# A change to a kernel

A Trainium2 kernel in raw Bass for eight cores. Each change is traced through the code before it is run; then its result is given, and at the end why.

## The inputs

From the reference program:

~~~python
D_MODEL = 1024
BATCH = 8
SEQ = 2048
DEPTH = 2
DEC_BATCH = 128
DEC_SEQ = 1
PAST_LEN = 16384
PAGE_SIZE = 128
N_MIXERS = 2
N_CONV_LAYERS = (DEPTH + 1) // 2
N_GMLP_LAYERS = DEPTH // 2
CONV_WIDTH = 31
CONV_CTX = CONV_WIDTH - 1
GMLP_CHUNK = 128
GMLP_WIDTH = 2 * D_MODEL
GMLP_GROUPS = 8
GMLP_GROUP_DIM = GMLP_WIDTH // GMLP_GROUPS
D_FF = -(-8 * D_MODEL // (3 * 256)) * 256
EPS = 1e-6
kernel_name = "hybrid_conformer_conv_chunk_gmlp_adaln_step"
def setup_inputs(seed: int = 0) -> dict:
    key = jax.random.key(seed)
    ks = iter(jax.random.split(key, 40))
    f32 = jnp.float32
    nrm = lambda shape, s: jax.random.normal(next(ks), shape, f32) * s
    gain = lambda shape: 1.0 + nrm(shape, 0.02)
    D, E, F, C, G = D_MODEL, GMLP_WIDTH, D_FF, GMLP_CHUNK, GMLP_GROUPS
    NA, NB = N_CONV_LAYERS, N_GMLP_LAYERS
    return {
        "x_prompt": nrm((BATCH, SEQ, D), 1.0),
        "x_sample": nrm((DEC_BATCH, DEC_SEQ, D), 1.0),
        "c_prompt": nrm((BATCH, D), 1.0),
        "c_sample": nrm((DEC_BATCH, D), 1.0),
        "state_conv": nrm((NA, DEC_BATCH, CONV_CTX, D), 0.5),
        "w_ada": nrm((DEPTH, D, 6 * D), 0.5 * D ** -0.5),
        "b_ada": nrm((DEPTH, 6 * D), 0.02),
        "norm_mix_g": gain((DEPTH, D)),
        "norm_ffn_g": gain((DEPTH, D)),
        "final_norm_g": gain((D,)),
        "conv_w_pw1": nrm((NA, D, 2 * D), D ** -0.5),
        "conv_b_pw1": nrm((NA, 2 * D), 0.02),
        "conv_w_dw": nrm((NA, CONV_WIDTH, D), CONV_WIDTH ** -0.5),
        "conv_b_dw": nrm((NA, D), 0.02),
        "conv_ln_g": gain((NA, D)),
        "conv_ln_b": nrm((NA, D), 0.02),
        "conv_w_pw2": nrm((NA, D, D), D ** -0.5),
        "conv_b_pw2": nrm((NA, D), 0.02),
        "gmlp_w_in": nrm((NB, D, 2 * E), D ** -0.5),
        "gmlp_b_in": nrm((NB, 2 * E), 0.02),
        "gmlp_ln_g": gain((NB, E)),
        "gmlp_ln_b": nrm((NB, E), 0.02),
        "gmlp_w_s": nrm((NB, G, C, C), C ** -0.5),
        "gmlp_b_s": gain((NB, G, C)),
        "gmlp_w_out": nrm((NB, E, D), E ** -0.5),
        "gmlp_b_out": nrm((NB, D), 0.02),
        "ffn_w_gate": nrm((DEPTH, D, F), D ** -0.5),
        "ffn_w_up": nrm((DEPTH, D, F), D ** -0.5),
        "ffn_w_down": nrm((DEPTH, F, D), F ** -0.5),
    }
~~~

## The kernel

This version passes the check below. Parts that the changes do not touch are left out, as marked.

~~~python
import contextlib
import numpy as np
import concourse.bass as bass
import concourse.mybir as mybir
from concourse.bass_utils import run_bass_kernel_spmd
F32 = mybir.dt.float32
BF16 = mybir.dt.bfloat16
I32 = mybir.dt.int32
AF = mybir.ActivationFunctionType
ALU = mybir.AluOpType
AX = mybir.AxisListType
NCORES = 8
D = 1024
KC = 8
SEQ = 2048
NT = 512
NTI = 4
NS = 16
E = 2048
EC = 16
FF = 2816
FCH = 22
CW = 31
CTX = 30
EPS = 1e-6
SLOT = 4096
NSLOT = 6
UNIT_CHUNKS = (4, 4, 4, 2, 4, 4)
NU = len(UNIT_CHUNKS)
PP_LAYOUT = [('nmg0', 8), ('nmg1', 8), ('nfg0', 8), ('nfg1', 8), ('fng', 8), ('bada0', 48), ('bada1', 48),
# ... lines 31 to 33 left out
PP_OFF = {}
# ... lines 35 to 38 left out
NPP = _o
NX = NS
SUBS = ((0, 0, 248, NX), (0, 248, 264, 0), (1, 0, NT, 0), (2, 0, NT, 0), (3, 0, NT, 0))
NSUB = len(SUBS)
LASTSUB = (1, 2, 3, 4)
def width(sub):
    return SUBS[sub][2] + SUBS[sub][3]
class Count:
    def __init__(self, known):
        self.sem = None
        self.n = 0
        self.known = known
        self.seen = {}
    def did(self, *key):
        self.n += 1
        self.seen[key] = self.n
        return self.sem, 1
    def landed(self, *key):
        self.n += 16
        self.seen[key] = self.n
        return self.sem, 16
    def mark(self, *key):
        self.seen[key] = self.n
    def at(self, *key):
        assert not self.known or key in self.known, key
        return self.sem, self.known.get(key, 1)
    def all(self):
        return self.sem, max(self.known.values(), default=1)
class Lane:
    def __init__(self, engine):
        self.engine = engine
        self.past = {}
    def wait_ge(self, sem, value):
        if self.past.get(sem.name, 0) < value:
            self.past[sem.name] = value
            self.engine.wait_ge(sem, value)
NORMS = {}
# ... lines 76 to 79 left out
    NORMS['g', _t] = dict(l=1, half=1, dst=33.5 if _t % 2 == 0 else 0, rs=71.5, tm=(73.5,), chunks=True)
    NORMS['h', _t] = dict(l=1, half=2, dst=(8, 33.5, 16.25, 24.25)[_t], rs=71.5, tm=(73.5,), chunks=False)
def weight_plan():
    def unit(l, u):
        return [('g', l, u), ('u', l, u), ('d', l, u)]
    p = [('ada', 0, j, h) for j in (1, 0) for h in (0, 1)] + [('pw1', h) for h in range(4)]
    p += [('ada', 0, j, h) for j in (2, 3, 4, 5) for h in (0, 1)]
    p += [('pw2', 0), ('pw2', 1)]
    a1 = [('ada', 1, j, h) for j in range(6) for h in (0, 1)]
    p += unit(0, 0) + a1[0:2] + unit(0, 1)
    for u in range(1, 5):
        p += a1[2 * u:2 * u + 2] + unit(0, u + 1)
    p += [('wv', h) for h in range(4)] + [('wu', 0, h) for h in range(4)]
    for t in range(NTI):
        if t:
            p += [('wu', t, h) for h in range(4)]
        if t == 0:
            p += a1[10:12]
        wo = [('wo', t, h) for h in range(4)]
        p += wo + unit(1, 0) if t == 2 else wo
    for u in range(1, NU):
        p += unit(1, u)
    return p
class Background:
    def __init__(self):
        self.q = []
    def add(self, tag, gen):
        self.q.append((tag, gen))
    def step(self, n=1):
        for _ in range(n):
            while self.q:
                if next(self.q[0][1], self) is self:
                    self.q.pop(0)
                    continue
                break
    def finish(self, tag):
        while any(t == tag for t, _ in self.q):
            for _ in self.q[0][1]:
                pass
            self.q.pop(0)
def stages():
    out = []
    emit = out.append
    bank_n = [0, 0]
    kept = set()
    bg = Background()
    def bank():
        while True:
            b = bank_n[0] % 8
            bank_n[0] += 1
            if b not in kept:
                return b
# ... lines 132 to 134 left out
    def pump(n=99):
        while plan and slots and n:
            n -= 1
            k, old = slots.pop(0)
            key = plan.pop(0)
            where[key] = k
            emit(('load', key, k, old))
    def free(key):
        emit(('free', key))
        slots.append((where[key], key))
        pump()
    def steps(g, n):
        for _ in range(n):
            next(g, None)
    def norm(nid):
        lag = len(NORMS[nid]['tm'])
        for a in (0, 4):
            emit(('nsq', nid, a))
            yield
        yield
        if nid in (('g', 1), ('h', 1), ('h', 2), ('h', 3)):
            yield
            yield
        emit(('nsum', nid, bank()))
        yield
        emit(('nrs', nid))
        yield
        for c in range(KC):
            if c >= lag:
                emit(('nfin', nid, c - lag))
            emit(('nst', nid, c))
            yield
        for c in range(KC - lag, KC):
            emit(('nfin', nid, c))
# ... lines 169 to 181 left out
    def sample_norm(nid):
        emit(('snsq', nid))
        yield
        yield
        emit(('sn', nid, bank()))
        yield
    def ada(l, j, h, b=None):
        emit(('ada', l, j, h, bank() if b is None else b))
        free(('ada', l, j, h))
        emit(('adat', l, j, h))
    def ffn_tile(l, u, sub, hid, place, tick):
        n = UNIT_CHUNKS[u]
        for hc in range(n):
            emit(('gu', l, u, sub, hc, bank(), bank(), hid, place))
            tick()
            if (l, u, sub, hc) == (1, NU - 1, NSUB - 1, 1):
                bg.step(1)
        if u == NU - 1 and sub == NSUB - 1:
            free(('g', l, u))
            free(('u', l, u))
            if l == 1:
                bg.finish(('fin', NTI - 2))
                emit(('lstart',))
                for h, m0 in ((0, 0), (0, 4), (1, 0)):
                    emit(('ldn', h, m0, [bank() for _ in range(4)], hid))
                emit(('lsum', 0, bank()))
                emit(('lrs', 0))
                emit(('ldn', 1, 4, [bank() for _ in range(4)], hid))
                emit(('lout', 0))
                emit(('lsum', 1, bank()))
                emit(('lrs', 1))
                emit(('lout', 1))
                return
        for m0 in (0, 4):
            banks = [bank() for _ in range(4)]
            emit(('dn', l, u, sub, m0, banks, hid))
            for mi in range(4):
                emit(('dnx', l, u, sub, m0 + mi, banks[mi], hid))
                if mi % 2 == 1:
                    tick()
    def ffn_phase(l, before=None, halves=(), last=None, done=()):
        it = 0
        for u in range(NU):
            if before is not None:
                before(u)
            lastu = u == NU - 1
            for sub in range(NSUB):
                t = SUBS[sub][0]
                if u == 0 and sub not in done:
                    bg.finish(('f' if l == 0 else 'h', t))
                if lastu and sub > 1 and last is not None:
                    last(t - 1)
                if u > 0 or sub not in done:
                    ffn_tile(l, u, sub, it % 2, 1, lambda: bg.step(1 if sub < 2 else 2))
                it += 1
                if t in (1, 2) and 2 * u + t - 1 < len(halves):
                    ada(*halves[2 * u + t - 1])
            for k in ('d',) if lastu else ('g', 'u', 'd'):
                free((k, l, u))
        if last is not None and l == 0:
            last(NTI - 1)
    def z_tile(t):
        for j in range(KC):
            emit(('z', t, j, bank(), bank()))
            yield
    un = [0]
    def taps(p):
        emit(('u', p, un[0] % 4))
        un[0] += 1
# ... lines 251 to 265 left out
    def ln_half(h):
        emit(('ln', h))
        kept.clear()
        yield
        def silu(c):
            emit(('silu', h, c))
            if c == 3:
                emit(('back', h, 0))
        for c in range(KC):
            emit(('lnc', h, c))
            if c > 0:
                silu(c - 1)
            yield
        silu(KC - 1)
        yield
    def finish_half(h):
        emit(('back', h, 1))
        emit(('again', h))
    def e_tile(t):
        for m in range(KC):
            emit(('e', t, m, bank()))
            yield
# ... lines 288 to 320 left out
    for _ in n0:
        pass
    halves = [(0, j, h) for j in (2, 3, 4, 5) for h in (0, 1)]
# ... lines 324 to 333 left out
    c0 = dw_half(0)
# ... lines 335 to 354 left out
    for _ in c0:
# ... lines 356 to 358 left out
    c1 = dw_half(1)
# ... lines 360 to 366 left out
    for _ in ln0:
        pass
    finish_half(0)
    steps(c1, 4)
    for h in range(4):
        free(('pw1', h))
    steps(c1, 4)
    emit(('csp',))
    e0, e1 = e_tile(0), e_tile(1)
    for k in range(4):
# ... lines 377 to 382 left out
                pass
    f0, f1 = norm(('f', 0)), norm(('f', 1))
    for k in range(4):
        steps(e1, (3, 3, 2, 0)[k])
        if k == 3:
            steps(f1, 1)
        steps(c1, 1)
        steps(f0, 4)
    for _ in c1:
        pass
    for _ in f0:
        pass
    steps(f1, 1)
    ln1 = ln_half(1)
    steps(ln1, 1)
    steps(f1, 3)
    ticks = [0]
    def tick():
        steps(f1, 1)
        if ticks[0] in (3, 5, 7, 8, 9, 11, 12, 13, 14):
            steps(ln1, 1)
        ticks[0] += 1
    ffn_tile(0, 0, 0, 0, 0, tick)
    ffn_tile(0, 0, 1, 1, 0, tick)
    for _ in ln1:
        pass
    finish_half(1)
    emit(('cssc',))
    ffn_tile(0, 0, 2, 0, 0, lambda: None)
    f2, f3 = norm(('f', 2)), norm(('f', 3))
    e2 = e_tile(2)
    steps(e2, 5)
    steps(f2, 1)
    for _ in e2:
        pass
    steps(f2, 1)
    e3 = e_tile(3)
    for n in (0, 3, 3, 3, 3, 0, 0, 0):
        steps(e3, 1)
        steps(f2, n)
# ... lines 423 to 427 left out
    def before(u):
        if 1 <= u <= 3:
            emit(('gset', u - 1, bank(), bank()) if u == 3 else ('gset', u - 1))
    def last0(t):
        if t in (0, 1):
            bg.add(('g', t), norm(('g', t)))
    ffn_phase(0, before, [(1, j, h) for j in range(5) for h in (0, 1)], last0, (0, 1, 2))
    bg.finish(('g', 0))
    def bank4():
        g = bank_n[1] % 2
        bank_n[1] += 1
        return 4 * g
    def v_tile(t):
        for q in range(4):
            emit(('v', t, q, bank4()))
            if t == 1 and q in (1, 2):
                ada(1, 5, q - 1, (bank_n[1] % 2) * 4 + 3)
# ... lines 445 to 476 left out
    def o_tile(t):
        ob = [bank(), bank()]
        if t == NTI - 1:
            for m in range(2):
                emit(('oa', t, m, ob[m]))
        for m in range(KC):
            emit(('o', t, m, ob[m] if m < 2 else bank()))
            if t == 0 and m % 2 == 1:
                emit(('so', m // 2, bank()))
            if m % 2 == 1:
                free(('wo', t, m // 2))
            bg.step(2 if t < NTI - 1 else 1)
    for _ in sample_norm('g'):
# ... lines 490 to 512 left out
    def last1(t):
        if t == 1:
            emit(('sfsq',))
            emit(('sfin', bank()))
        bg.add(('fin', t), final(t))
    ffn_phase(1, last=last1)
    return out
def build_program():
    first = lay_program(None)[1]
    return lay_program(first)[0]
def lay_program(known):
    nc = bass.Bass("TRN2", target_bir_lowering=False)
    def din(name, shape):
        return nc.dram_tensor(name, list(shape), F32, kind="ExternalInput").ap()
    def dout(name, shape):
        return nc.dram_tensor(name, list(shape), F32, kind="ExternalOutput").ap()
    def scratch(name, shape):
        return nc.dram_tensor(name, list(shape), BF16, kind="Internal").ap()
# ... lines 531 to 557 left out
    SCR = {(n, h): scratch("scr_%s%d" % (n, h), [128, 4096]) for n in ('wu', 'wo') for h in range(4)}
    def sb(name, shape, dt=F32):
        return nc.alloc_sbuf_tensor(name, list(shape), dt)
    X = sb("X", [128, KC, SEQ])
    XS = sb("XS", [128, KC, NS])[:, :, :]
    PP = sb("PP", [128, NPP])
    ONES = sb("ONESB", [128, 128], BF16)[:, :]
    CS = sb("CS", [128, KC, 1 + NS], BF16)[:, :, :]
    MOD = sb("MOD0", [128, 6, KC, 1 + NS])
    DER = sb("DER0", [128, 3, KC, 1 + NS])
    ZS = sb("ZS", [128, KC, NS])[:, :, :]
    VF = sb("VFs", [128, EC, NS])[:, :, :]
    ST2 = sb("ST2", [128, 3 * NS])
    HB1 = sb("HB1", [128, 8])
    ZL = sb("ZL", [128, KC, 32])
    WORK = (nc.sbuf_base + 31) // 32 * 32
    WEND = nc.sbuf_usable_end // 32 * 32
    TEMP = WEND - WORK - NSLOT * SLOT * 2
    PS = nc.alloc_psum_tensor("PS", [128, 8, 512], F32)
    made = {}
    def at(name, kb, shape, dt=F32):
        lo = int(kb * 1024)
        size = int(np.prod(shape[1:])) * (4 if dt == F32 else 2)
        assert lo % 32 == 0 and lo + size <= TEMP, (name, kb)
        if (name, lo) not in made:
            v = nc.alloc_sbuf_tensor_at("%s_%d" % (name, len(made)), list(shape), dt, offset=WORK + lo)
            made[name, lo] = v[tuple(slice(None) for _ in shape)]
        return made[name, lo]
    WNAME = {'ada': 'Wada', 'pw1': 'Wpw1', 'pw2': 'Wpw2', 'g': 'Wg', 'u': 'Wu', 'd': 'Wd', 'wv': 'Wv', 'wu': 'Wgu',
# ... lines 587 to 600 left out
    ORDER = stages()
    W = {}
    SLOT_OF = {}
    for st in ORDER:
# ... lines 605 to 610 left out
    def ppc(name, c):
        o, w = PP_OFF[name]
        return PP[:, o + c:o + c + 1]
    def ppv(name):
        o, w = PP_OFF[name]
        return PP[:, o:o + w]
    def xc(t, c):
        return X[:, c, t * NT:(t + 1) * NT]
    def x3(t, a=0, b=KC):
        return X[:, a:b, t * NT:(t + 1) * NT]
    def modcol(j, c):
        return MOD[:, j, c, 0:1]
    def mods(j):
        return MOD[:, j, :, 1:1 + NS]
    def dercol(j, c):
        return DER[:, j, c, 0:1]
    def ders(j):
        return DER[:, j, :, 1:1 + NS]
    o_w = PP_OFF['wdw'][0]
    WDW = PP[:, o_w:o_w + 248].rearrange("p (c k) -> p c k", c=KC)
    CIN = at("CIN", 62.5, [128, KC, 1 + NS])
    SG = at("SG", 16, [128, NT])
    ZT = at("ZT", 20, [128, 4, KC, 136], BF16)
    ZR = [at("ZR", kb, [128, 2, 4, KC, 136], BF16) for kb in (28.5, 45.5)]
    U = [at("U", 62.5 + 2.25 * i, [128, 9, 32, 4], BF16) for i in range(4)]
    YB = [at("YB", 71.5 + 2 * i, [128, NT], BF16) for i in range(2)]
    YQ = [at("YQ", 72.5 + 2 * i, [128, NT], BF16) for i in range(2)]
    WK = at("WK", 75.5, [128, 32, 9, 4], BF16)
    DE = at("DE", 77.75, [128, 32, 4], BF16)
    OQ = at("OQ", 78, [128, 128], BF16)
    CTXF = at("CTXF", 45.5, [128, KC, NS, CTX])
    SA = at("SA", 18, [128, 2 * KC, NS])
    YS = at("YS", 19, [128, KC, NS])
    HBS = at("HBS", 19.5, [128, KC, NS], BF16)
    BBS = at("BBS", 19.75, [128, KC, NS], BF16)
    BBR = [at("BBR", kb, [128, 4, KC, 256], BF16) for kb in (28.5, 45.5)]
    BBC = [[at("BBC", kb + 8 * k, [128, 4, 4, 256], BF16) for k in range(2)] for kb in (0, 28.5)]
    LN = [[at("LN", kb, [128, 256]) for kb in kbs] for kbs in ((78.25, 79.25, 80.25), (82.5, 83.5, 78.5))]
    TT = [at("TT", 78.5 + 2 * i, [128, NT]) for i in range(2)]
    TTS = at("TTS", 82.5, [128, KC, NS])
    HID = [[at("HID", kb, [128, 4, NT], BF16) for kb in kbs] for kbs in ((62.5, 66.5), (41.5, 45.5))]
    SGT = [[at("SGT", kb, [128, NT]) for kb in kbs] for kbs in ((70.5, 72.5), (49.5, 51.5))]
    SGS = [at("SGS", kb, [128, KC, NS]) for kb in (61.5, 32.5)]
    R = at("R", 57.5, [128, EC, 128])
    ROW = R[0:2, :, :].rearrange("p c t -> p (c t)")
    WT = at("WT", 65.5, [128, 8, 128], BF16)
    BVHL = at("BVHL", 67.5, [128, E], BF16)
    TRILB = at("TRILB", 75.5, [128, 128], BF16)
    VS = [at("V", kb, [128, E]) for kb in (8, 49.5)]
    VNB = at("VNB", 16.25, [128, 4, E], BF16)
    UMS = at("UMS", 32.5, [128, EC, NS], BF16)
    VBS = at("VBS", 84.25, [128, EC, NS], BF16)
    STT = [at("ST", 33.25 + 0.125 * i, [128, 32]) for i in range(2)]
    UM = at("UM", 41.5, [128, EC, NT], BF16)
    UF = [at("Uf", 75.5 + 2 * i, [128, NT]) for i in range(2)]
    MX = [at("MX", 79.5 + 2 * i, [128, NT]) for i in range(2)]
    FRS = at("fRS", 53.5, [128, NT])
    FSQ = at("fSQ", 57.5, [128, KC, NT], BF16)
    FRH = at("fRH", 53.5, [128, 2, NT // 2])
    FSH = at("fSH", 57.5, [128, 2, KC, NT // 2], BF16)
    def norm_out(nid):
        if nid in (('f', 0), ('h', 0)):
            return hf0(nid[0])[:, :, NX:NX + NT]
        return at("H" + nid[0], NORMS[nid]['dst'], [128, KC, NT], BF16)
    def hf0(half):
        return at("H" + half, NORMS[half, 0]['dst'], [128, KC, NX + NT], BF16)
    def norm_rs(nid):
        return at("RS" + nid[0], NORMS[nid]['rs'], [128, NT])
    def norm_tm(nid, c):
        tm = NORMS[nid]['tm']
        return at("TM" + nid[0], tm[c % len(tm)], [128, NT])
    SNORM = {'c': (HBS, ST2[:, 0:NS], SA[:, 0:KC, :], 0, 0),
# ... lines 683 to 687 left out
    HS = SNORM['g'][0]
    def vbuf(t, q):
        return VS[q % 2 if t == 0 else 0]
    def hf(l, sub):
        t, c0, n, ns = SUBS[sub]
        half = 'f' if l == 0 else 'h'
        if t:
            return norm_out((half, t))
        return hf0(half)[:, :, NX + c0 - ns:NX + c0 + n]
# ... lines 697 to 705 left out
    C = {n: Count((known or {}).get(n, {})) for n in names}
    PE, ACT, DVE, POOL = C['pe_done'], C['act_done'], C['dve_done'], C['pool_done']
    SLOTS = [C['slot%d' % k] for k in range(NSLOT)]
    def weights(key):
        return SLOTS[SLOT_OF[key]].at(key)
    def x_there(nid, c):
        l, t = nid
        if l == 'c':
            return C['x%d' % (c // 4)].at() if t == 0 else C['x%d' % (t + 1)].at()
        if l == 'f':
            return DVE.at('e', t, c)
        if l == 'g':
            return DVE.at('dnx', 0, NU - 1, LASTSUB[t], c)
        return DVE.at('o', t, c)
    def tensor(pe):
        empty = {}
        def fill(b, who):
            for w in empty.get(b, ()):
                pe.wait_ge(*w)
            empty[b] = who
        def group(out, pairs, start=True, stop=True):
            n = len(pairs)
            for i, (a, m) in enumerate(pairs):
                ins = pe.engine.matmul(out, lhsT=a, rhs=m, start=(start and i == 0), stop=(stop and i == n - 1))
            return ins
        for st in ORDER:
# ... lines 732 to 744 left out
            elif k == 'nsum':
                _, nid, b = st
                H = norm_out(nid)
# ... lines 748 to 756 left out
            elif k == 'z':
                _, t, j, bg, bv = st
                H = norm_out(('c', t))
# ... lines 760 to 829 left out
                    ins = group(PS[:, b, m * NS:(m + 1) * NS], [(w[:, kc, o:o + 128], BBS[:, kc, :]) for kc in range(KC)])
                ins.then_inc(*PE.did('se'))
            elif k == 'gu':
                _, l, u, sub, hc, b1, b2, hid, place = st
                H, n = hf(l, sub), width(sub)
                wg, wu = W['g', l, u], W['u', l, u]
                cols = slice(hc * 128, (hc + 1) * 128)
                half = 'f' if l == 0 else 'h'
                pe.wait_ge(*weights(('g', l, u)))
                fill(b1, [ACT.at('sg', l, u, sub, hc)])
                pe.wait_ge(*ACT.at('nfin', (half, SUBS[sub][0]), KC - 1))
                if SUBS[sub][3]:
                    pe.wait_ge(*DVE.at('sn', half))
                group(PS[:, b1, 0:n], [(wg[:, kc, cols], H[:, kc, :]) for kc in range(KC)]).then_inc(*PE.did('g', l, u, sub, hc))
                pe.wait_ge(*weights(('u', l, u)))
                fill(b2, [DVE.at('hid', l, u, sub, hc)])
                group(PS[:, b2, 0:n], [(wu[:, kc, cols], H[:, kc, :]) for kc in range(KC)]).then_inc(*PE.did('u', l, u, sub, hc))
            elif k == 'dn':
                _, l, u, sub, m0, banks, hid = st
                n, w = UNIT_CHUNKS[u], width(sub)
                wd, hd = W['d', l, u], HID[0 if (l, u) == (0, 0) and sub < 3 else 1][hid]
                pe.wait_ge(*weights(('d', l, u)))
                for mi in range(4):
                    m = m0 + mi
                    fill(banks[mi], [DVE.at('dnx', l, u, sub, m)])
                    pe.wait_ge(*DVE.at('hid', l, u, sub, n - 2))
                    group(PS[:, banks[mi], 0:w], [(wd[:, hc, m * 128:(m + 1) * 128], hd[:, hc, 0:w]) for hc in range(n - 1)],
                          stop=False)
            elif k == 'dnx':
                _, l, u, sub, m, b, hid = st
                n, w = UNIT_CHUNKS[u], width(sub)
                wd, hd = W['d', l, u], HID[0 if (l, u) == (0, 0) and sub < 3 else 1][hid]
                pe.wait_ge(*DVE.at('hid', l, u, sub, n - 1))
                group(PS[:, b, 0:w], [(wd[:, n - 1, m * 128:(m + 1) * 128], hd[:, n - 1, 0:w])],
                      start=False).then_inc(*PE.did('dnx', l, u, sub, m))
            elif k == 'gset' and st[1] == 2:
                for hb in range(2):
# ... lines 867 to 872 left out
            elif k == 'v':
                _, t, q, b0 = st
                H = norm_out(('g', t))
# ... lines 876 to 904 left out
            elif k == 'ug':
                _, t, c, b = st
                H = norm_out(('g', t))
# ... lines 908 to 980 left out
    def scalar(act):
        a = act.engine
        def root(rs, ps, key, scale):
            a.activation(out=rs, in_=ps, func=AF.Ln, bias=EPS, scale=scale).then_inc(*ACT.did(*key))
            act.wait_ge(*ACT.at(*key))
            return a.activation(out=rs, in_=rs, func=AF.Exp, scale=-0.5)
        for st in ORDER:
# ... lines 988 to 991 left out
            elif k == 'nsq':
# ... lines 993 to 1008 left out
                H = norm_out(nid)
                a.activation(out=H[:, c:c + 4, :], in_=x3(nid[1], c, c + 4), func=AF.Square).then_inc(*ACT.did('nsq', nid, c))
            elif k == 'nrs':
                nid = st[1]
                act.wait_ge(*PE.at('nsum', nid))
                if nid[1] > 0 and nid[0] != 'f':
                    act.wait_ge(*DVE.at('nst', (nid[0], nid[1] - 1), KC - 1))
                elif nid[0] == 'g':
                    act.wait_ge(*DVE.at('hid', 0, 0, 2, 3))
                elif nid[0] == 'h':
                    act.wait_ge(*DVE.at('sn', 'h'))
                elif nid == ('f', 1):
# ... lines 1021 to 1122 left out
                act.wait_ge(*PE.at('sln'))
                a.activation(out=BBS, in_=YS, func=AF.Silu).then_inc(*ACT.did('sln', 'silu'))
            elif k == 'gu':
                _, l, u, sub, hc, b1, b2, hid, place = st
                n = width(sub)
                act.wait_ge(*PE.at('g', l, u, sub, hc))
                if hc > 1:
                    act.wait_ge(*DVE.at('hid', l, u, sub, hc - 2))
                elif (l, u, sub) == (0, 0, 0):
                    act.wait_ge(*PE.at('st', 1, 15))
                elif (l, u, sub) == (0, 0, 3):
                    act.wait_ge(*C['bin2'].at())
                    act.wait_ge(*C['bin3'].at())
                elif (l, u, sub) == (1, 0, 0):
                    act.wait_ge(*PE.at('o', 3, KC - 1))
                else:
                    pu, ps = (u, sub - 1) if sub else (u - 1, NSUB - 1)
                    act.wait_ge(*DVE.at('hid', l, pu, ps, UNIT_CHUNKS[pu] - 2 + hc))
                a.activation(out=SGT[place][hc % 2][:, 0:n], in_=PS[:, b1, 0:n], func=AF.Silu).then_inc(*ACT.did('sg', l, u, sub, hc))
            elif k == 'v':
                _, t, q, b0 = st
# ... lines 1144 to 1215 left out
    def vector(dve):
        v = dve.engine
        def tt(out, in0, in1, op):
            return v.tensor_tensor(out=out, in0=in0, in1=in1, op=op)
        def ts(out, in0, s1, op0, s2=None, op1=None):
            if s2 is None:
                return v.tensor_scalar(out=out, in0=in0, scalar1=s1, scalar2=None, op0=op0)
            return v.tensor_scalar(out=out, in0=in0, scalar1=s1, scalar2=s2, op0=op0, op1=op1)
        def stt(out, in0, s, in1, op0, op1):
            return v.scalar_tensor_tensor(out=out, in0=in0, scalar=s, in1=in1, op0=op0, op1=op1)
        def step(ins, *key):
            ins.then_inc(*DVE.did(*key))
            dve.wait_ge(*DVE.at(*key))
        def wide(ap, n):
            return ap.unsqueeze(2).broadcast_to([128, n, NS])
        def deep(ap, n):
            return ap.unsqueeze(1).broadcast_to([128, n, NS])
        for st in ORDER:
# ... lines 1234 to 1392 left out
                step(tt(TTS, TTS, ders(1), ALU.add), 'se', 1)
                tt(XS, XS, TTS, ALU.add).then_inc(*DVE.did('se'))
            elif k == 'gu':
                _, l, u, sub, hc, b1, b2, hid, place = st
                n = width(sub)
                dve.wait_ge(*ACT.at('sg', l, u, sub, hc))
                dve.wait_ge(*PE.at('u', l, u, sub, hc))
                if hc == 0:
                    if hid_user[l, u, sub] is not None:
                        dve.wait_ge(*PE.at(*hid_user[l, u, sub]))
                    elif (l, u, sub) == (0, 0, 3):
                        dve.wait_ge(*C['bin2'].at())
                        dve.wait_ge(*C['bin3'].at())
                tt(HID[place][hid][:, hc, 0:n], SGT[place][hc % 2][:, 0:n], PS[:, b2, 0:n], ALU.mult).then_inc(*DVE.did('hid', l, u, sub, hc))
            elif k == 'dnx':
                _, l, u, sub, m, b, hid = st
                t, c0, n, ns = SUBS[sub]
                dve.wait_ge(*PE.at('dnx', l, u, sub, m))
                dve.wait_ge(*DVE.at('mod', l, 5, 1))
                dve.wait_ge(*(DVE.at('dnx', l, u - 1, sub, m) if u else DVE.at('e' if l == 0 else 'o', t, m)))
                if u == 0:
                    dve.wait_ge(*ACT.at('nsq', ('f' if l == 0 else 'h', t), 4))
                x, gs = xc(t, m)[:, c0:c0 + n], SGS[0 if (l, u) == (0, 0) else 1]
                ins = stt(x, PS[:, b, ns:ns + n], modcol(5, m), x, ALU.mult, ALU.add)
                if ns:
                    ins.then_inc(*DVE.did('dnp', l, u, sub, m))
# ... lines 1419 to 1424 left out
                if ns and m == KC - 1:
                    dve.wait_ge(*DVE.at('dnx', l, u, sub, m))
                    if u == 0:
                        dve.wait_ge(*ACT.at('snsq', 'f' if l == 0 else 'h'))
                    tt(XS, XS, gs, ALU.add).then_inc(*DVE.did('xs', l, u))
            elif k == 'gset':
                if st[1] == 0:
                    dve.wait_ge(*PE.at('dnx', 0, 0, 2, KC - 1))
                    v.memset(BVHL, 0.0).then_inc(*DVE.did('bv0'))
                elif st[1] == 1:
                    dve.wait_ge(*C['wst'].at())
# ... lines 1436 to 1542 left out
    def gpsimd(pool):
        g = pool.engine
        going = []
        def turn():
            if len(going) >= 3:
                pool.wait_ge(*going[-3])
        def begun(c, *key):
            going.append(c.at(*key))
        for st in ORDER:
# ... lines 1552 to 1560 left out
            elif k == 'load':
# ... lines 1562 to 1566 left out
                if old is not None:
                    pool.wait_ge(*PE.at('free', old))
                    if old[0] in ('wu', 'wo') and old[1] == 0:
                        pool.wait_ge(*C['keep%d' % ((0 if old[0] == 'wu' else 4) + old[2])].at())
                if key == ('g', 0, 0):
                    pool.wait_ge(*C['bin0'].at())
                    pool.wait_ge(*C['bin1'].at())
                turn()
                g.dma_start(out=W[key].rearrange("p a b -> p (a b)"), in_=src).then_inc(*SLOTS[slot].landed(key))
# ... lines 1576 to 1586 left out
            elif k == 'ln' and st[1]:
# ... lines 1588 to 1590 left out
                for c in range(KC):
                    y = X[:, c, h * 1024:(h + 1) * 1024].rearrange("p (b s) -> p b s", b=4)
                    pool.wait_ge(*ACT.at('yq', h, 2 * c + 1))
                    g.tensor_tensor(out=y, in0=y, in1=mean.unsqueeze(1).broadcast_to([128, 4, 256]),
                                    op=ALU.subtract).then_inc(*POOL.did('lnm', h, c))
            elif k == 'gset' and st[1] == 0:
                pool.wait_ge(*PE.at('dnx', 0, 0, 2, KC - 1))
                turn()
                g.dma_start(out=WT, in_=wsT_d[:, :, :]).then_inc(*C['wst'].landed())
                begun(C['wst'])
                pool.wait_ge(*ACT.at('nfin', ('f', 3), KC - 1))
                turn()
                g.dma_start(out=TRILB, in_=tril_d[:, :]).then_inc(*C['tril'].landed())
# ... lines 1604 to 1608 left out
    def sync(sp):
        s = sp.engine
        for st in ORDER:
# ... lines 1612 to 1636 left out
            elif k == 'back':
# ... lines 1638 to 1642 left out
                else:
                    sp.wait_ge(*C['bin0'].at())
                    sp.wait_ge(*C['bin1'].at())
                    sp.wait_ge(*ACT.at('nfin', ('f', 0), KC - 1))
                for b4 in range(4):
                    s.dma_start(out=BBC[h][half][32 * b4:32 * b4 + 32].rearrange("i q c s -> i q (c s)"),
                                in_=BBR[h][:, b4, 4 * half:4 * half + 4, :].rearrange("p c s -> p (c s)")
                                ).then_inc(*C['bin%d' % i].landed())
# ... lines 1651 to 1659 left out
            elif k == 'cssc':
                s.dma_start(out=cssc_d[:, :, :], in_=sc_d[:, 1:CTX, :]).then_inc(*C['cssc'].landed())
            elif k == 'gset' and st[1] < 2:
                if st[1] == 0:
                    sp.wait_ge(*PE.at('dnx', 0, 0, 2, KC - 1))
                    sp.wait_ge(*DVE.at('xs', 0, 0))
                    sp.wait_ge(*C['bin2'].at())
                    sp.wait_ge(*C['bin3'].at())
                    s.dma_start(out=ROW, in_=rw_d[0:2, 0:E]).then_inc(*C['row'].landed())
                else:
# ... lines 1670 to 1703 left out
    held = {}
    for st in ORDER:
# ... lines 1706 to 1717 left out
            sg_user[st[1], st[2]] = held.get('sg')
            held['sg'] = st[0:3]
        elif st[0] == 'gu' and st[4] == 0:
            l, u, t, hid, place = st[1], st[2], st[3], st[7], st[8]
            hid_user[l, u, t] = held.get((place, hid))
            held[place, hid] = ('dnx', l, u, t, KC - 1)
    with contextlib.ExitStack() as es:
        for n in names:
            C[n].sem = es.enter_context(nc.semaphore(n))
        block = es.enter_context(nc.Block())
        @block.tensor
        def _(e):
            tensor(Lane(e))
        @block.scalar
        def _(e):
            scalar(Lane(e))
        @block.vector
        def _(e):
            vector(Lane(e))
        @block.gpsimd
        def _(e):
            gpsimd(Lane(e))
        @block.sync
        def _(e):
            sync(Lane(e))
    return nc, {n: C[n].seen for n in names}
_NC_CACHE = {}
PERM = np.arange(128).reshape(32, 4).T.reshape(-1)
ORDER = (np.arange(NTI)[:, None] * NT + np.arange(NT).reshape(128, 4).T.reshape(1, -1)).reshape(-1)
def _cols(v):
    v = np.asarray(v, dtype=np.float32).reshape(-1, 128)
    return np.ascontiguousarray(v.T)
def kernel(x_prompt, x_sample, c_prompt, c_sample, state_conv, w_ada, b_ada, norm_mix_g, norm_ffn_g,
# ... lines 1751 to 1788 left out
    oq = np.ascontiguousarray(np.tile(np.eye(4, dtype=np.float32), (32, 32)))
# ... lines 1790 to 1798 left out
    f0 = 0
# ... lines 1800 to 1809 left out
        xs = np.ascontiguousarray(x_sample[i * NS:(i + 1) * NS, 0].reshape(NS, KC, 128).transpose(2, 1, 0))
# ... lines 1811 to 1821 left out
    R = res.results
# ... lines 1823 to 1835 left out
~~~

## The check

Each version is built for the chip and then run in the instruction-level simulator with its race detector on. The run must end, and the outputs must be finite and agree with the reference within bounds. A version can fail by a data race, a semaphore race, a deadlock, NaN or inf, wrong values, a read of memory that it has not written, or a refusal by the build. The simulator fills memory that was never written with NaN and refuses most reads of bytes that still belong to an earlier tile.

## Change 1, to the kernel above

~~~diff
--- before.py
+++ after.py
@@ -41,6 +41,13 @@
 SUBS = ((0, 0, 248, NX), (0, 248, 264, 0), (1, 0, NT, 0), (2, 0, NT, 0), (3, 0, NT, 0))
 NSUB = len(SUBS)
 LASTSUB = (1, 2, 3, 4)
+EARLY = 2
+def is_early(l, u, sub):
+    return l == 0 and u < EARLY and sub < 3
+def place_of(l, u, sub):
+    if not is_early(l, u, sub):
+        return 1
+    return 2 if (u, sub) in ((0, 0), (0, 1)) else 0
 def width(sub):
     return SUBS[sub][2] + SUBS[sub][3]
 class Count:
@@ -80,12 +87,14 @@
     NORMS['g', _t] = dict(l=1, half=1, dst=33.5 if _t % 2 == 0 else 0, rs=71.5, tm=(73.5,), chunks=True)
     NORMS['h', _t] = dict(l=1, half=2, dst=(8, 33.5, 16.25, 24.25)[_t], rs=71.5, tm=(73.5,), chunks=False)
 def weight_plan():
-    def unit(l, u):
-        return [('g', l, u), ('u', l, u), ('d', l, u)]
+    def unit(l, u, *early):
+        return [('g', l, u) + early, ('u', l, u) + early, ('d', l, u) + early]
     p = [('ada', 0, j, h) for j in (1, 0) for h in (0, 1)] + [('pw1', h) for h in range(4)]
     p += [('ada', 0, j, h) for j in (2, 3, 4, 5) for h in (0, 1)]
     p += [('pw2', 0), ('pw2', 1)]
     a1 = [('ada', 1, j, h) for j in range(6) for h in (0, 1)]
+    for u in range(EARLY):
+        p += unit(0, u, 'early')
     p += unit(0, 0) + a1[0:2] + unit(0, 1)
     for u in range(1, 5):
         p += a1[2 * u:2 * u + 2] + unit(0, u + 1)
@@ -189,10 +198,10 @@
         emit(('ada', l, j, h, bank() if b is None else b))
         free(('ada', l, j, h))
         emit(('adat', l, j, h))
-    def ffn_tile(l, u, sub, hid, place, tick):
+    def ffn_tile(l, u, sub, hid, tick):
         n = UNIT_CHUNKS[u]
         for hc in range(n):
-            emit(('gu', l, u, sub, hc, bank(), bank(), hid, place))
+            emit(('gu', l, u, sub, hc, bank(), bank(), hid))
             tick()
             if (l, u, sub, hc) == (1, NU - 1, NSUB - 1, 1):
                 bg.step(1)
@@ -219,7 +228,7 @@
                 emit(('dnx', l, u, sub, m0 + mi, banks[mi], hid))
                 if mi % 2 == 1:
                     tick()
-    def ffn_phase(l, before=None, halves=(), last=None, done=()):
+    def ffn_phase(l, before=None, halves=(), last=None):
         it = 0
         for u in range(NU):
             if before is not None:
@@ -227,12 +236,12 @@
             lastu = u == NU - 1
             for sub in range(NSUB):
                 t = SUBS[sub][0]
-                if u == 0 and sub not in done:
+                if u == 0 and not is_early(l, u, sub):
                     bg.finish(('f' if l == 0 else 'h', t))
                 if lastu and sub > 1 and last is not None:
                     last(t - 1)
-                if u > 0 or sub not in done:
-                    ffn_tile(l, u, sub, it % 2, 1, lambda: bg.step(1 if sub < 2 else 2))
+                if not is_early(l, u, sub):
+                    ffn_tile(l, u, sub, it % 2, lambda: bg.step(1 if sub < 2 else 2))
                 it += 1
                 if t in (1, 2) and 2 * u + t - 1 < len(halves):
                     ada(*halves[2 * u + t - 1])
@@ -367,10 +376,10 @@
     for _ in ln0:
         pass
     finish_half(0)
-    steps(c1, 4)
+    steps(c1, 3)
     for h in range(4):
         free(('pw1', h))
-    steps(c1, 4)
+    steps(c1, 3)
     emit(('csp',))
     e0, e1 = e_tile(0), e_tile(1)
     for k in range(4):
@@ -383,40 +392,53 @@
                 pass
     f0, f1 = norm(('f', 0)), norm(('f', 1))
     for k in range(4):
-        steps(e1, (3, 3, 2, 0)[k])
-        if k == 3:
-            steps(f1, 1)
+        steps(e1, 2)
+        steps(f0, 4)
         steps(c1, 1)
-        steps(f0, 4)
-    for _ in c1:
-        pass
     for _ in f0:
         pass
-    steps(f1, 1)
     ln1 = ln_half(1)
-    steps(ln1, 1)
-    steps(f1, 3)
     ticks = [0]
-    def tick():
+    def early_tick():
+        k = ticks[0]
+        ticks[0] += 1
+        if k < 6:
+            steps(c1, 1)
+            if k == 5:
+                steps(f1, 3)
+                steps(ln1, 1)
+            return
         steps(f1, 1)
-        if ticks[0] in (3, 5, 7, 8, 9, 11, 12, 13, 14):
+        if k >= 14 and k % 2 == 0 or k >= 24:
             steps(ln1, 1)
-        ticks[0] += 1
-    ffn_tile(0, 0, 0, 0, 0, tick)
-    ffn_tile(0, 0, 1, 1, 0, tick)
+    ffn_tile(0, 0, 0, 0, early_tick)
+    ffn_tile(0, 0, 1, 1, early_tick)
+    for _ in f1:
+        pass
+    ffn_tile(0, 0, 2, 0, early_tick)
+    for k in ('g', 'u', 'd'):
+        free((k, 0, 0, 'early'))
+    emit(('cssc',))
+    ffn_tile(0, 1, 0, 1, early_tick)
     for _ in ln1:
         pass
     finish_half(1)
-    emit(('cssc',))
-    ffn_tile(0, 0, 2, 0, 0, lambda: None)
+    ffn_tile(0, 1, 1, 0, early_tick)
+    e2, e3 = e_tile(2), e_tile(3)
+    steps(e2, 4)
     f2, f3 = norm(('f', 2)), norm(('f', 3))
-    e2 = e_tile(2)
-    steps(e2, 5)
-    steps(f2, 1)
+    left = [4]
+    def e2_tick():
+        if left[0] > 0:
+            left[0] -= 1
+            steps(e2, 1)
+        else:
+            steps(f2, 1)
+    ffn_tile(0, 1, 2, 1, e2_tick)
     for _ in e2:
         pass
-    steps(f2, 1)
-    e3 = e_tile(3)
+    for k in ('g', 'u', 'd'):
+        free((k, 0, 1, 'early'))
     for n in (0, 3, 3, 3, 3, 0, 0, 0):
         steps(e3, 1)
         steps(f2, n)
@@ -431,7 +453,7 @@
     def last0(t):
         if t in (0, 1):
             bg.add(('g', t), norm(('g', t)))
-    ffn_phase(0, before, [(1, j, h) for j in range(5) for h in (0, 1)], last0, (0, 1, 2))
+    ffn_phase(0, before, [(1, j, h) for j in range(5) for h in (0, 1)], last0)
     bg.finish(('g', 0))
     def bank4():
         g = bank_n[1] % 2
@@ -648,9 +670,9 @@
     LN = [[at("LN", kb, [128, 256]) for kb in kbs] for kbs in ((78.25, 79.25, 80.25), (82.5, 83.5, 78.5))]
     TT = [at("TT", 78.5 + 2 * i, [128, NT]) for i in range(2)]
     TTS = at("TTS", 82.5, [128, KC, NS])
-    HID = [[at("HID", kb, [128, 4, NT], BF16) for kb in kbs] for kbs in ((62.5, 66.5), (41.5, 45.5))]
-    SGT = [[at("SGT", kb, [128, NT]) for kb in kbs] for kbs in ((70.5, 72.5), (49.5, 51.5))]
-    SGS = [at("SGS", kb, [128, KC, NS]) for kb in (61.5, 32.5)]
+    HID = [[at("HID", kb, [128, 4, NT], BF16) for kb in kbs] for kbs in ((62.5, 66.5), (41.5, 45.5), (32.5, 36.5))]
+    SGT = [[at("SGT", kb, [128, NT]) for kb in kbs] for kbs in ((70.5, 72.5), (49.5, 51.5), (40.5, 42.5))]
+    SGS = [at("SGS", kb, [128, KC, NS]) for kb in (28.5, 61.5, 32.5)]
     R = at("R", 57.5, [128, EC, 128])
     ROW = R[0:2, :, :].rearrange("p c t -> p (c t)")
     WT = at("WT", 65.5, [128, 8, 128], BF16)
@@ -706,6 +728,8 @@
     C = {n: Count((known or {}).get(n, {})) for n in names}
     PE, ACT, DVE, POOL = C['pe_done'], C['act_done'], C['dve_done'], C['pool_done']
     SLOTS = [C['slot%d' % k] for k in range(NSLOT)]
+    def wkey(k, l, u, sub):
+        return (k, l, u, 'early') if is_early(l, u, sub) else (k, l, u)
     def weights(key):
         return SLOTS[SLOT_OF[key]].at(key)
     def x_there(nid, c):
@@ -830,25 +854,27 @@
                     ins = group(PS[:, b, m * NS:(m + 1) * NS], [(w[:, kc, o:o + 128], BBS[:, kc, :]) for kc in range(KC)])
                 ins.then_inc(*PE.did('se'))
             elif k == 'gu':
-                _, l, u, sub, hc, b1, b2, hid, place = st
+                _, l, u, sub, hc, b1, b2, hid = st
                 H, n = hf(l, sub), width(sub)
-                wg, wu = W['g', l, u], W['u', l, u]
+                kg, ku = wkey('g', l, u, sub), wkey('u', l, u, sub)
+                wg, wu = W[kg], W[ku]
                 cols = slice(hc * 128, (hc + 1) * 128)
                 half = 'f' if l == 0 else 'h'
-                pe.wait_ge(*weights(('g', l, u)))
+                pe.wait_ge(*weights(kg))
                 fill(b1, [ACT.at('sg', l, u, sub, hc)])
                 pe.wait_ge(*ACT.at('nfin', (half, SUBS[sub][0]), KC - 1))
                 if SUBS[sub][3]:
                     pe.wait_ge(*DVE.at('sn', half))
                 group(PS[:, b1, 0:n], [(wg[:, kc, cols], H[:, kc, :]) for kc in range(KC)]).then_inc(*PE.did('g', l, u, sub, hc))
-                pe.wait_ge(*weights(('u', l, u)))
+                pe.wait_ge(*weights(ku))
                 fill(b2, [DVE.at('hid', l, u, sub, hc)])
                 group(PS[:, b2, 0:n], [(wu[:, kc, cols], H[:, kc, :]) for kc in range(KC)]).then_inc(*PE.did('u', l, u, sub, hc))
             elif k == 'dn':
                 _, l, u, sub, m0, banks, hid = st
                 n, w = UNIT_CHUNKS[u], width(sub)
-                wd, hd = W['d', l, u], HID[0 if (l, u) == (0, 0) and sub < 3 else 1][hid]
-                pe.wait_ge(*weights(('d', l, u)))
+                kd = wkey('d', l, u, sub)
+                wd, hd = W[kd], HID[place_of(l, u, sub)][hid]
+                pe.wait_ge(*weights(kd))
                 for mi in range(4):
                     m = m0 + mi
                     fill(banks[mi], [DVE.at('dnx', l, u, sub, m)])
@@ -858,7 +884,7 @@
             elif k == 'dnx':
                 _, l, u, sub, m, b, hid = st
                 n, w = UNIT_CHUNKS[u], width(sub)
-                wd, hd = W['d', l, u], HID[0 if (l, u) == (0, 0) and sub < 3 else 1][hid]
+                wd, hd = W[wkey('d', l, u, sub)], HID[place_of(l, u, sub)][hid]
                 pe.wait_ge(*DVE.at('hid', l, u, sub, n - 1))
                 group(PS[:, b, 0:w], [(wd[:, n - 1, m * 128:(m + 1) * 128], hd[:, n - 1, 0:w])],
                       start=False).then_inc(*PE.did('dnx', l, u, sub, m))
@@ -1014,7 +1040,7 @@
                 if nid[1] > 0 and nid[0] != 'f':
                     act.wait_ge(*DVE.at('nst', (nid[0], nid[1] - 1), KC - 1))
                 elif nid[0] == 'g':
-                    act.wait_ge(*DVE.at('hid', 0, 0, 2, 3))
+                    act.wait_ge(*DVE.at('hid', 0, EARLY - 1, 2, 3))
                 elif nid[0] == 'h':
                     act.wait_ge(*DVE.at('sn', 'h'))
                 elif nid == ('f', 1):
@@ -1123,21 +1149,21 @@
                 act.wait_ge(*PE.at('sln'))
                 a.activation(out=BBS, in_=YS, func=AF.Silu).then_inc(*ACT.did('sln', 'silu'))
             elif k == 'gu':
-                _, l, u, sub, hc, b1, b2, hid, place = st
-                n = width(sub)
+                _, l, u, sub, hc, b1, b2, hid = st
+                n, place = width(sub), place_of(l, u, sub)
                 act.wait_ge(*PE.at('g', l, u, sub, hc))
-                if hc > 1:
-                    act.wait_ge(*DVE.at('hid', l, u, sub, hc - 2))
-                elif (l, u, sub) == (0, 0, 0):
+                if sgt_user[l, u, sub, hc] is not None:
+                    act.wait_ge(*DVE.at('hid', *sgt_user[l, u, sub, hc]))
+                elif place == 2:
+                    act.wait_ge(*C['bin0'].at())
+                    act.wait_ge(*C['bin1'].at())
+                elif place == 0:
                     act.wait_ge(*PE.at('st', 1, 15))
-                elif (l, u, sub) == (0, 0, 3):
+                else:
                     act.wait_ge(*C['bin2'].at())
                     act.wait_ge(*C['bin3'].at())
-                elif (l, u, sub) == (1, 0, 0):
+                if (l, u, sub, hc) == (1, 0, 0, 0):
                     act.wait_ge(*PE.at('o', 3, KC - 1))
-                else:
-                    pu, ps = (u, sub - 1) if sub else (u - 1, NSUB - 1)
-                    act.wait_ge(*DVE.at('hid', l, pu, ps, UNIT_CHUNKS[pu] - 2 + hc))
                 a.activation(out=SGT[place][hc % 2][:, 0:n], in_=PS[:, b1, 0:n], func=AF.Silu).then_inc(*ACT.did('sg', l, u, sub, hc))
             elif k == 'v':
                 _, t, q, b0 = st
@@ -1393,14 +1419,19 @@
                 step(tt(TTS, TTS, ders(1), ALU.add), 'se', 1)
                 tt(XS, XS, TTS, ALU.add).then_inc(*DVE.did('se'))
             elif k == 'gu':
-                _, l, u, sub, hc, b1, b2, hid, place = st
-                n = width(sub)
+                _, l, u, sub, hc, b1, b2, hid = st
+                n, place = width(sub), place_of(l, u, sub)
                 dve.wait_ge(*ACT.at('sg', l, u, sub, hc))
                 dve.wait_ge(*PE.at('u', l, u, sub, hc))
                 if hc == 0:
                     if hid_user[l, u, sub] is not None:
                         dve.wait_ge(*PE.at(*hid_user[l, u, sub]))
-                    elif (l, u, sub) == (0, 0, 3):
+                    elif place == 2:
+                        dve.wait_ge(*C['bin0'].at())
+                        dve.wait_ge(*C['bin1'].at())
+                    elif place == 0:
+                        dve.wait_ge(*PE.at('st', 1, 15))
+                    else:
                         dve.wait_ge(*C['bin2'].at())
                         dve.wait_ge(*C['bin3'].at())
                 tt(HID[place][hid][:, hc, 0:n], SGT[place][hc % 2][:, 0:n], PS[:, b2, 0:n], ALU.mult).then_inc(*DVE.did('hid', l, u, sub, hc))
@@ -1412,7 +1443,7 @@
                 dve.wait_ge(*(DVE.at('dnx', l, u - 1, sub, m) if u else DVE.at('e' if l == 0 else 'o', t, m)))
                 if u == 0:
                     dve.wait_ge(*ACT.at('nsq', ('f' if l == 0 else 'h', t), 4))
-                x, gs = xc(t, m)[:, c0:c0 + n], SGS[0 if (l, u) == (0, 0) else 1]
+                x, gs = xc(t, m)[:, c0:c0 + n], SGS[u if l == 0 and u < EARLY else 2]
                 ins = stt(x, PS[:, b, ns:ns + n], modcol(5, m), x, ALU.mult, ALU.add)
                 if ns:
                     ins.then_inc(*DVE.did('dnp', l, u, sub, m))
@@ -1429,7 +1460,7 @@
                     tt(XS, XS, gs, ALU.add).then_inc(*DVE.did('xs', l, u))
             elif k == 'gset':
                 if st[1] == 0:
-                    dve.wait_ge(*PE.at('dnx', 0, 0, 2, KC - 1))
+                    dve.wait_ge(*PE.at('dnx', 0, EARLY - 1, 2, KC - 1))
                     v.memset(BVHL, 0.0).then_inc(*DVE.did('bv0'))
                 elif st[1] == 1:
                     dve.wait_ge(*C['wst'].at())
@@ -1568,7 +1599,7 @@
                     pool.wait_ge(*PE.at('free', old))
                     if old[0] in ('wu', 'wo') and old[1] == 0:
                         pool.wait_ge(*C['keep%d' % ((0 if old[0] == 'wu' else 4) + old[2])].at())
-                if key == ('g', 0, 0):
+                if key == ('g', 0, 0, 'early'):
                     pool.wait_ge(*C['bin0'].at())
                     pool.wait_ge(*C['bin1'].at())
                 turn()
@@ -1594,7 +1625,7 @@
                     g.tensor_tensor(out=y, in0=y, in1=mean.unsqueeze(1).broadcast_to([128, 4, 256]),
                                     op=ALU.subtract).then_inc(*POOL.did('lnm', h, c))
             elif k == 'gset' and st[1] == 0:
-                pool.wait_ge(*PE.at('dnx', 0, 0, 2, KC - 1))
+                pool.wait_ge(*PE.at('dnx', 0, EARLY - 1, 2, KC - 1))
                 turn()
                 g.dma_start(out=WT, in_=wsT_d[:, :, :]).then_inc(*C['wst'].landed())
                 begun(C['wst'])
@@ -1644,6 +1675,8 @@
                     sp.wait_ge(*C['bin0'].at())
                     sp.wait_ge(*C['bin1'].at())
                     sp.wait_ge(*ACT.at('nfin', ('f', 0), KC - 1))
+                    sp.wait_ge(*PE.at('dnx', 0, 0, 1, KC - 1))
+                    sp.wait_ge(*DVE.at('xs', 0, 0))
                 for b4 in range(4):
                     s.dma_start(out=BBC[h][half][32 * b4:32 * b4 + 32].rearrange("i q c s -> i q (c s)"),
                                 in_=BBR[h][:, b4, 4 * half:4 * half + 4, :].rearrange("p c s -> p (c s)")
@@ -1661,8 +1694,8 @@
                 s.dma_start(out=cssc_d[:, :, :], in_=sc_d[:, 1:CTX, :]).then_inc(*C['cssc'].landed())
             elif k == 'gset' and st[1] < 2:
                 if st[1] == 0:
-                    sp.wait_ge(*PE.at('dnx', 0, 0, 2, KC - 1))
-                    sp.wait_ge(*DVE.at('xs', 0, 0))
+                    sp.wait_ge(*PE.at('dnx', 0, EARLY - 1, 2, KC - 1))
+                    sp.wait_ge(*DVE.at('xs', 0, EARLY - 1))
                     sp.wait_ge(*C['bin2'].at())
                     sp.wait_ge(*C['bin3'].at())
                     s.dma_start(out=ROW, in_=rw_d[0:2, 0:E]).then_inc(*C['row'].landed())
@@ -1718,9 +1751,16 @@
             sg_user[st[1], st[2]] = held.get('sg')
             held['sg'] = st[0:3]
         elif st[0] == 'gu' and st[4] == 0:
-            l, u, t, hid, place = st[1], st[2], st[3], st[7], st[8]
+            l, u, t, hid = st[1], st[2], st[3], st[7]
+            place = place_of(l, u, t)
             hid_user[l, u, t] = held.get((place, hid))
             held[place, hid] = ('dnx', l, u, t, KC - 1)
+    sgt_user = {}
+    for st in ORDER:
+        if st[0] == 'gu':
+            i = place_of(*st[1:4]), st[4] % 2
+            sgt_user[st[1:5]] = held.get(('sgt', i))
+            held['sgt', i] = st[1:5]
     with contextlib.ExitStack() as es:
         for n in names:
             C[n].sem = es.enter_context(nc.semaphore(n))
~~~

### Trace

1. Hunks in order.
- `EARLY`, `is_early`, `place_of`: layer 0, units 0 and 1, subs 0 to 2 become early; place 2 holds (0,0,0) and (0,0,1), place 0 the other four tiles, place 1 the rest.
- `weight_plan`: six 4-part keys before `unit(0, 0)`.
- `ffn_tile`, `ffn_phase`: `place` and `done` dropped.
- Schedule: c1, e1, f1, ln1, e2, f2, `cssc` and `back` move.
- `HID`, `SGT`, `SGS` gain regions at 32.5 to 44.5, 28.5 and 61.5 KB.
- `wkey`: PE picks early weights.
- ACT: `sgt_user` replaces the old SGT waits; the g `nrs` wait moves to unit 1.
- DVE: new hc 0 waits, `SGS` index, `gset` wait.
- Pool and SP: waits moved to unit 1; `back` for half 1 gains two waits.

2. Weight slots (six). With the two pw2 slots held until e3, the four pw1 frees load early g00, u00, d00, g01. Is d01 loaded before tile (0,1,0)? After (0,0,2), `free((k, 0, 0, 'early'))` releases three slots: u01, d01, then the late g(0,0). After (0,1,2), three more: u(0,0), d(0,0), a1[0]. The pw2 release then gives a1[1] and g(0,1). `ada(*halves[0])` and `halves[1]` find both loaded, and their frees bring u(0,1) and d(0,1) before unit 1 of `ffn_phase`. No use precedes its load. The code that turns a key into `src` and `W` is left out; keys already have two to four parts.

3. Place 2 against the conv buffers. HID 32.5–40.5, SGT 40.5–44.5 and SGS[0] 28.5–29 all lie in BBR[0] (28.5 + 16 = 44.5). BBR[0] is read by the half 0 `back` DMAs. First ACT write: `sgt_user` is None for (0,0,0,0) and (0,0,0,1), so `elif place == 2` waits bin0 and bin1. DVE waits the same at hc 0 of both tiles, whose `hid_user` is None. SGS[0] is written later on DVE, behind those waits. Each bin wait uses its last landed count.

4. Place 2 against the later occupant. BBC[1] takes 28.5–44.5. Can its DMA land while (0,0,1) still reads HID? SP now waits `PE.at('dnx', 0, 0, 1, KC - 1)`; TensorE matmuls complete in program order, and that one needed every `hid`, so all SGT[2] reads are over too. `DVE.at('xs', 0, 0)` covers SGS[0]. Closed by those two lines.
Deadlock side: eight ticks per tile, so ticks 0–7, 8–15, 16–23. ln1 steps at 5, then 14, 16, 18, 20, 22; `back` half 0 comes with c = 4 at tick 22, after tile (0,0,1). SP waits on nothing emitted later.

5. The f0 norm's temporaries. The existing `nfin ('f', 0)` wait before BBC[1] hints that some f0 buffer is in 28.5–44.5. (0,0,0) on PE waits `nfin` f0 KC-1 before its first gate matmul, and ACT and DVE write place 2 only after PE. f1's RS and TM offsets are left out; the `nfin ('f', 3)` wait before TRILB at 75.5 suggests the later f temporaries lie there. Nothing printed contradicts it.

6. Place 0 (62.5–74.5) overlays U, YB and YQ. First user is now (0,0,2): hc 0 and 1 on ACT and hc 0 on DVE wait `PE.at('st', 1, 15)`. (0,1,0) with hid 1 has no user, so it waits likewise; (0,1,1) waits dnx of (0,0,2), (0,1,2) that of (0,1,0). Taps precede the statistics on PE. The final c1 piece must be emitted by tick 5: printed steps are 3 + 3 + 4 + 6 = 16, matching pieces 0 to 15 if no other steps exist; `dw_half` is left out. A shortfall would trip the `at` assertion. Not decidable further.

7. c1 between open dn groups. At tick 4, dnx 0 and 1 are issued and dn groups 2 and 3 are still open. Could `bank()` hand c1 one of those open banks? With two kept banks, four of six belong to dn, leaving two others; with four kept, the next are the two whose dnx is already issued, and `fill` waits for `DVE.at('dnx', ...)`. A step taking up to two banks is safe. Tick 6 gives `nsum` f1 a fifth bank after `kept.clear()`.

8. SGT rotation. `sgt_user` tracks (place, hc % 2). (0,0,1,0) waits hid (0,0,0,2). Unit 3 has two chunks: the next unit's hc 0 finds hc 0 of the previous tile. (0,0,3) hc 0 and 1: None, place 1, bin2 and bin3. (1,0,0,0): layer 0's last user plus the retained `o` wait; hc 1 follows on strict FIFO ACT. The `held` keys do not clash.

9. Removed e1 spacing: e1 now ends at k = 3, after f0's nst 0 to 6. In the former order f0's `nsq`, `nrs` and nst 0–2 already preceded e1's end, and `nsq` writes H itself, so H of f0 cannot rest on BBC[0] being finished. f1's nsq moves later, at tick 5, after e1. (0,0,2) is preceded by `for _ in f1`.

10. e2 and f2: 4 steps, then four gu ticks finish e2 (8); four dnx ticks give f2 its nsq pair, the blank and nsum. Then 12 more steps complete it. e2 uses BBC[1] after `finish_half(1)`. TT (78.5) meets LN[1] only after ln1 has been emitted, as before; the e waits are left out.

11. Residuals. dnx (0,1,sub) waits dnx (0,0,sub), emitted earlier for every sub. xs(0,1) waits its own later dnx, behind xs(0,0) on DVE. SGS[1] at 61.5 is past BBR[1] (ends 61.5) and inside ZR[1], dead after c1. ROW (57.5–65.5) waits xs(0, EARLY-1) and dnx(0,1,2). WT, BVHL and the g RS at 71.5 likewise moved to unit 1.

12. `cssc` moves ahead of the last `back`; it is a DRAM copy with its own semaphore, and adds no dependency.

13. Weighing: no printed fault. The riskiest new access is BBC[1] landing over HID[2], SGT[2] and SGS[0], closed by the dnx and xs waits in `back`. Remaining doubt lies in left-out lines: c1's length, f offsets, and key unpacking for 4-part keys. A pass is the forecast.

Verdict before the run: it passes the check (chance of passing: 77 in 100).

### Result

The version passed the check.

## Why change 1 passed

A near version deadlocked:

~~~text
DeadlockException: Deadlock detected!
simulate(): machine quiescent with 5 timeline(s) still parked — deadlock:
  Core 0: ACT waits for PE, PE waits for ACT.
  Core 0: ACT is stuck at I-12251 (EventSemaphore, just before kernel.py:1156): pe_done (Sem100) is 199 and must be >= 200. PE I-2577 (Matmult, kernel.py:742) would add 1, but comes 8 instructions after I-2569, where PE is stuck; 1177 more instructions would add to it.
[cut]
~~~

From that version to this one:

~~~diff
--- before.py
+++ after.py
@@ -414,4 +414,6 @@
     ffn_tile(0, 0, 0, 0, early_tick)
     ffn_tile(0, 0, 1, 1, early_tick)
+    for _ in f1:
+        pass
     ffn_tile(0, 0, 2, 0, early_tick)
     for k in ('g', 'u', 'd'):
@@ -426,5 +428,14 @@
     steps(e2, 4)
     f2, f3 = norm(('f', 2)), norm(('f', 3))
-    ffn_tile(0, 1, 2, 1, lambda: (steps(e2, 1), steps(f2, 1)))
+    left = [4]
+    def e2_tick():
+        if left[0] > 0:
+            left[0] -= 1
+            steps(e2, 1)
+        else:
+            steps(f2, 1)
+    ffn_tile(0, 1, 2, 1, e2_tick)
+    for _ in e2:
+        pass
     for k in ('g', 'u', 'd'):
         free((k, 0, 1, 'early'))
~~~

The tightest place is the f1 norm in front of tile (0,0,2). In the code, PE's `gu` waits `ACT.at('nfin', (half, SUBS[sub][0]), KC - 1)`, ACT's `gu` waits `PE.at('g', ...)`, and each engine follows ORDER. So the last `nfin` must be emitted before that tile's first `gu`.

f1 needs 14 resumptions: two nsq, a blank, nsum, nrs, eight nst, then the closing `nfin` loop. The ticks give 3 at k = 5 and one each at k = 6 to 15, which is 13. `for _ in f1: pass` supplies the fourteenth.

Without it, the last `nfin` comes at tick 16, behind `('gu', 0, 0, 2, 0, ...)`. ACT then waits in that `gu` for the gate group while PE waits for ACT. The message fits: PE is stuck eight instructions before the incrementing matmul, the length of a KC = 8 gate group. It names no tile, but up to that `gu` the two versions emit the same list except for this closing `nfin`, and the passing version gets through it, so the first place to block is (0,0,2).

The second hunk likely closes another cycle (not run): the old lambda emitted f2's second nsq after only six e2 steps, ahead of later e2 steps and their `gu`. The nsq wait lines are left out.

On a chip. No chip run of this version is shown, and a pass in the simulator leaves that open.

The trace in hindsight. The forecast was right. The deciding line appears only in one clause of step 9, "preceded by `for _ in f1`"; the steps were not counted (13 of 14 by tick 15), so the one-step margin went unseen. Step 10 did count e2 before f2 correctly. One slip in step 1 changes nothing: it lists 61.5 KB among the regions gained, but `SGS` already had 61.5, and only 28.5 is new to it. Steps 2, 5, 6, 7 and 9 lean on left-out lines: slot holdings, the f offsets, the length of c1, the number of kept banks, and any earlier e1 steps. The pass settles these doubts for the simulator only.

To carry over. When generators interleave work across in-order queues that wait on each other, count the resumptions a producer needs, its trailing code after the last yield included, against those given before its first consumer is emitted.
